# A change to a kernel

A Trainium2 kernel in Tile. Each change is traced through the code before it is run; then its result is given, and at the end why.

## The inputs

From the reference program:

~~~python
D_MODEL = 1024
BATCH = 1
SEQ = 256
DEPTH = 2
HEAD_DIM = 64
EPS = 1e-6
S5_WIDTH = 256
S5_GROUP = 16
S5_GROUPS = S5_WIDTH // S5_GROUP
S5_STATE = 64
CONV_WIDTH = D_MODEL - S5_WIDTH
CONV_HEADS = CONV_WIDTH // HEAD_DIM
CONV_K = 3
IN_EVEN = S5_WIDTH + 3 * CONV_WIDTH
MOBA_HEADS = 4
NSA_HEADS = 12
NSA_KV_HEADS = 2
NSA_GROUP = NSA_HEADS // NSA_KV_HEADS
MOBA_W = MOBA_HEADS * HEAD_DIM
NSA_W = NSA_HEADS * HEAD_DIM
KV_W = NSA_KV_HEADS * HEAD_DIM
IN_ODD = 3 * MOBA_W + NSA_W + 6 * KV_W + 3 * NSA_HEADS
MOBA_BLOCK = 256
MOBA_TOPK = 3
CMP_BLOCK = 32
CMP_STRIDE = 16
CMP_HIDDEN = 256
SEL_BLOCK = 64
SEL_TOPK = 8
WINDOW = 512
Q_BLOCK = 64
FORCED_SCORE = 1e4
N_GROUPS = 4
EXPERTS_PER_GROUP = 4
N_EXPERTS = N_GROUPS * EXPERTS_PER_GROUP
EXPERT_TOPK = 2
EXPERT_FF = 256
kernel_name = 'hybrid_s5_conv_moba_nsa_hmoe'
~~~

The reference program's inputs, by name, type and shape:

~~~text
x: float32 [1, 256, 1024]
ev_norm_mix: float32 [1, 1024]
ev_w_in: float32 [1, 1024, 2560]
ev_w_out: float32 [1, 1024, 1024]
s5_lam_re: float32 [1, 16, 64]
s5_lam_im: float32 [1, 16, 64]
s5_log_dt: float32 [1, 16]
s5_b_re: float32 [1, 16, 64, 16]
s5_b_im: float32 [1, 16, 64, 16]
s5_c_re: float32 [1, 16, 16, 64]
s5_c_im: float32 [1, 16, 16, 64]
s5_d: float32 [1, 256]
s5_w_glu: float32 [1, 256, 256]
conv_w: float32 [1, 3, 768]
conv_b: float32 [1, 768]
od_norm_mix: float32 [1, 1024]
od_w_in: float32 [1, 1024, 2340]
od_w_out: float32 [1, 1024, 1024]
moba_q_norm: float32 [1, 64]
moba_k_norm: float32 [1, 64]
nsa_q_norm: float32 [1, 64]
nsa_kcmp_norm: float32 [1, 64]
nsa_ksel_norm: float32 [1, 64]
nsa_kwin_norm: float32 [1, 64]
cmp_pe_k: float32 [1, 32, 64]
cmp_w1_k: float32 [1, 2048, 256]
cmp_w2_k: float32 [1, 256, 64]
cmp_pe_v: float32 [1, 32, 64]
cmp_w1_v: float32 [1, 2048, 256]
cmp_w2_v: float32 [1, 256, 64]
moe_norm: float32 [2, 1024]
moe_w_group: float32 [2, 1024, 4]
moe_b_group: float32 [2, 4]
moe_w_expert: float32 [2, 1024, 16]
moe_b_expert: float32 [2, 16]
moe_w_gate: float32 [2, 16, 1024, 256]
moe_w_up: float32 [2, 16, 1024, 256]
moe_w_down: float32 [2, 16, 256, 1024]
~~~

## The kernel

This version passes the check below. Parts that the changes do not touch are left out, as marked.

~~~python
import math
from contextlib import ExitStack
import concourse.bass as bass
import concourse.tile as tile
from concourse import mybir
from concourse._compat import with_exitstack
F32 = mybir.dt.float32
F32R = mybir.dt.float32r
BF = mybir.dt.bfloat16
I32 = mybir.dt.int32
AF = mybir.ActivationFunctionType
OP = mybir.AluOpType
AX = mybir.AxisListType
EPS = 1e-6
RND = 12582912.0
LOG2E = 1.4426950408889634
LN2H, LN2L = 0.693359375, -2.12194440e-4
EXPC = (1 / 720, 1 / 120, 1 / 24, 1 / 6, 0.5, 1.0, 1.0)
NEG = -1e30
P = 128
_CST = {}
_SML = {}
_S5 = {}
def _table(d, items):
    o = 0
    for n, w in items:
        d[n] = (o, w)
        o += w
    return o
NCST = _table(_CST, [("tri", 128), ("iota", 64), ("cmask", 128), ("m01", 32), ("blk", 128), ("rep", 192), ("bm", 6), ("first", 16)])
NSM0 = 8 * 3 + 12 + 32 + 128
NSML = _table(_SML, [("ldt", 8), ("lr", 8), ("li", 8), ("trig", 12), ("gcol", 32), ("ident", 128),
                     ("d", 2), ("cw", 18), ("cb", 6), ("gain", 6),
                     ("rb", 40), ("wr", 320), ("pe", 32), ("w2", 256)])
NS5 = _table(_S5, [("b", 256), ("c", 256), ("glu", 512)])
KN = dict(w0=10, w1=6, w2=9, w3=4, ord='T0 S3 C1 M3 E2 Q V-1 D', lo="v" * 14 + "ppvvpppvv" + "p" * 13, y1=3, y3=3, y4=2, y5=3, y7=2, y6=1, yc1=1, yc2=2, yc3=1, qh=9, qa=4, q0=2, ahead=3, dp=(1, 3, 5, 7, 9, 11, 13))
OD_SLABS = [(0, 512), (512, 292), (804, 512), (1316, 512), (1828, 512)]
@with_exitstack
def tile_trunk(ctx: ExitStack, tc: tile.TileContext, x, cst, sml, s5c, ev_w_in, ev_w_out, od_w_in, od_w_out,
               cw1k, cw1v, w_gate, w_up, w_down, out, stop=9):
    nc = tc.nc
    pe, ve, ac, po, sy = nc.tensor, nc.vector, nc.scalar, nc.gpsimd, nc.sync
    cpool = ctx.enter_context(tc.tile_pool(name="consts", bufs=1))
    ring = ctx.enter_context(tc.tile_pool(name="ring", bufs=10))
    big = ctx.enter_context(tc.tile_pool(name="big", bufs=1))
    psum = ctx.enter_context(tc.tile_pool(name="psum", bufs=2, space=bass.MemoryType.PSUM))
    def ps(tag, shape, dt=F32):
        return psum.tile(shape, dt, name=tag, tag=tag, bufs={"acc": 3, "mm": 2, "tp": 2, "o": 1}[tag])
    ctx.enter_context(tc.manual_schedule())
    h = big.tile([P, 2, 1024], F32, name="h")
    S = cpool.tile([P, NSML], F32, name="sml")
    C = cpool.tile([P, NCST], F32, name="cst")
    sy.dma_start(S[:, :NSM0], sml[:, :NSM0])
    for t in range(2):
        sy.dma_start(h[:, t], x[t * P:(t + 1) * P, :])
    def cs(n):
        o, w = _CST[n]
        return C[:, o:o + w]
    def sm(n):
        o, w = _SML[n]
        return S[:, o:o + w]
    ident = sm("ident")
    zero = cpool.tile([P, P], BF, name="zero")
    ve.memset(zero, 0.0)
    spare = cpool.tile([P, 1], F32, name="spare")
    ve.memset(spare, 1.0)
    gcol = sm("gcol").rearrange("p (i c) -> p i c", i=4)
    def slab():
        return ring.tile([P, 2048], F32, name="slab")
    def load_ev(i, parts=1):
        out = []
        for k in range(2):
            s = slab().rearrange("p (i n) -> p i n", i=2)
            n = 2 // parts
            for m in range(parts):
                o = 4 * i + 2 * k + m * n
                sy.dma_start(s[:, m * n:(m + 1) * n], ev_w_in[o:o + n].rearrange("i p n -> p i n"))
            out += [s[:, m].rearrange("p (c n) -> p c n", c=8) for m in range(2)]
        return out
    def load_od(i):
        off, n = OD_SLABS[i]
        out = []
        for k in range(2):
            s = slab()[:, :4 * n]
            sy.dma_start(s, bass.AP(tensor=od_w_in.tensor, offset=od_w_in.offset + off * 1024 + k * 4 * n,
                                    ap=[[8 * n, P], [1, 4 * n]]))
            out.append(s.rearrange("p (c n) -> p c n", c=4))
        return out
    def load_out(src):
        out = []
        for k in range(4):
            s = slab().rearrange("p (c n) -> p c n", c=2)
            sy.dma_start(s, src[k * 2 * P:(k + 1) * 2 * P, :].rearrange("(c p) n -> p c n", p=P))
            out += [s[:, 0], s[:, 1]]
        return out
    def load_expert(l, e, s=None):
        out = []
        for m in range(2):
            v = (slab() if s is None else s[m]).rearrange("p (k c n) -> p k c n", k=2, c=4)
            for k, w in enumerate((w_gate, w_up)):
                sy.dma_start(v[:, k], w[l, e].rearrange("(p c) f -> p c f", c=8)[:, 4 * m:4 * m + 4])
            out.append(v)
        return out
    def load_down(l, e):
        out = []
        for k in range(2):
            s = slab().rearrange("p (c n) -> p c n", c=2)
            sy.dma_start(s, w_down[l, e + k].rearrange("(p c) d -> p c d", c=2))
            out.append(s)
        return out
    MAGIC = float(0x5F3759DF)
    half = [slice(0, 64), slice(64, 128)]
    def rsq2(pool, y, v, shape, eng=None):
        e = eng or ve
        t = [pool.tile(list(shape), F32, name=f"rsq{i}_{len(shape)}_{shape[-1]}", bufs=2) for i in range(2)]
# ... lines 116 to 125 left out
    def sumsq(ss, t):
        junk = big.tile([P, 1024], BF, name="junk")
        ac.activation(junk, h[:, t], AF.Square, accum_out=ss[:, t:t + 1])
    def rstd(ss, eng=None):
        if eng is ac:
            rs, e = big.tile([P, 2], F32, name="rs", bufs=2), [big.tile([P, 2], F32, name=f"rt{i}", bufs=2) for i in range(2)]
            ve.tensor_scalar(ss, ss, 1.0 / 1024, EPS, op0=OP.mult, op1=OP.add)
            ac.activation(e[0], ss, AF.Sqrt)
            ve.reciprocal(rs, e[0])
            ve.tensor_tensor(e[1], rs, rs, op=OP.mult)
            ve.scalar_tensor_tensor(e[1], e[1], -0.5, ss, op0=OP.mult, op1=OP.mult)
            ve.scalar_tensor_tensor(rs, e[1], 1.5, rs, op0=OP.add, op1=OP.mult)
            return rs
        rs = big.tile([P, 2], F32, name="rs", bufs=2)
        (eng or ve).tensor_scalar(ss, ss, 1.0 / 1024, EPS, op0=OP.mult, op1=OP.add)
        rsq2(big, rs, ss, (P, 2), eng)
        return rs
    def new_ss():
        return big.tile([P, 2], F32, name="ss", bufs=2)
    def split(hi, lo, src, eng=None):
        ac.activation(hi, src, AF.Copy)
        (eng or ve).tensor_tensor(lo, src, hi.bitcast(F32), op=OP.subtract)
    def copy(i, o, s):
        if i % 2:
            ac.activation(o, s, AF.Copy)
        else:
            ve.tensor_copy(o, s)
    def col(v, c):
        return v.rearrange("k (p c) -> k c p", c=8)[:, c]
    def h_T(i):
        xh = big.tile([P, 8, 256], F32R, name="xh")
        xl = big.tile([P, 8, 256], F32R, name="xl")
# ... lines 158 to 174 left out
    def warm(n):
        p = ps("tp", [P, 512])
        for _ in range(n):
            pe.matmul(p.rearrange("p (a n) -> p a n", a=4), zero, zero[:, None, :].to_broadcast([P, 4, P]), start=True,
                      stop=True)
    def late_consts():
        nonlocal identb, trib, cmaskb, onesb, wr
        identb = cpool.tile([P, P], BF, name="identb")
        po.tensor_copy(identb, ident)
        trib = cpool.tile([P, P], BF, name="trib")
        po.tensor_copy(trib, cs("tri"))
        cmaskb = cpool.tile([P, P], BF, name="cmaskb")
        po.tensor_copy(cmaskb, cs("cmask"))
        onesb = cpool.tile([P, P], BF, name="onesb")
        po.memset(onesb, 1.0)
        o = _SML["wr"][0]
        wr = S[:, o:o + 400]
# ... lines 192 to 195 left out
    def even():
        wb = 5
        with tc.tile_pool(name="even", bufs=1, reuse_waits="tile") as sp:
            order = [("u", 0), ("u", 1)] + [(k, j) for j in range(6) for k in ("xc", "gc", "gb")]
            W, slabs = {}, {}
            def weights(i):
                if i < 20:
                    wh = sp.tile([P, 8, P], F32R, name="w", bufs=wb)
                    wl = sp.tile([P, 8, P], F32R, name="w", bufs=wb)
                    split(wh, wl, slabs[i // 4][i % 4], po if i > 15 and i % 2 else ve)
                    W[i] = [wh, wl]
# ... lines 207 to 219 left out
            xh, xl, more = h_T(0)
            def mm(i, c0, c1):
                if c0 == 0:
                    W[i].append(ps("mm" if i > 1 else "acc", [P, 256]))
                wh, wl, p = W[i]
                for c in range(c0, c1):
                    for n, (a, b) in enumerate(((wh, xh), (wh, xl), (wl, xh))):
                        pe.matmul(p, a[:, c], b[:, c], start=(c == 0 and n == 0), stop=(c == 7 and n == 2))
                return p
# ... lines 229 to 237 left out
            rB = sp.tile([P, 2, 256], F32, name="rB")
            yh = big.tile([P, 8, 256], F32R, name="yh")
            yl = big.tile([P, 8, 256], F32R, name="yl")
            uT = sp.tile([P, 2, 256], F32, name="uT")
            z = sp.tile([P, 258], F32, name="z")
# ... lines 243 to 248 left out
            for i, (k, j) in enumerate(order):
# ... lines 250 to 255 left out
                        pr = ps("tp", [P, 256])
# ... lines 257 to 265 left out
                elif k == "xc":
                    st["xc"] = sp.tile([P, 256], F32, name="xc")
                    tt(st["xc"], p, rB[:, 1], op=OP.mult)
                elif k == "gc":
                    tt(z[:, 2:], p, st["xc"], op=OP.mult)
                    cv = sp.tile([P, 256], F32, name="cv")
# ... lines 272 to 277 left out
                else:
                    y = sp.tile([P, 256], F32, name="yb")
                    tt(y, p, st["cv"], op=OP.mult)
                    split(yh[:, 2 + j], yl[:, 2 + j], y)
                if i == 18:
                    dense = Dense(lambda: sp.tile([P, 1024], F32R, name="w", bufs=wb), 1024,
# ... lines 284 to 292 left out
    class Dense:
        def __init__(s, alloc, n, units, yh, yl, pool):
            s.alloc, s.n, s.units, s.yh, s.yl, s.pool, s.W, s.done = alloc, n, units, yh, yl, pool, {}, 0
        def weights(s, k):
            while s.done < min(k, len(s.units)):
                _, v, o = s.units[s.done]
                wh, wl = s.alloc(), s.alloc()
                ac.activation(wh, v[:, o:o + s.n], AF.Copy)
                (po if s.done in s.pool else ve).tensor_tensor(wl, v[:, o:o + s.n], wh.bitcast(F32), op=OP.subtract)
                s.W[s.done] = wh, wl
                s.done += 1
        def mm(s, i, t, acc, first, last):
            c = s.units[i][0]
            wh, wl = s.W[i]
            for m, (a, b) in enumerate(((s.yh, wh), (s.yl, wh), (s.yh, wl))):
                for f in range(s.n // 512):
                    pe.matmul(acc[t, f], a[:, c, t * P:(t + 1) * P], b[:, f * 512:(f + 1) * 512],
                              start=(first and m == 0), stop=(last and m == 2))
# ... lines 311 to 323 left out
        def add(s, t, acc):
            for f in range(s.n // 512):
                o = s.units[-1][2] if s.n == 512 else f * 512
                v = h[:, t, o:o + 512]
                ve.tensor_tensor(v, v, acc[t, f], op=OP.add)
    class S5:
        def __init__(s, sp):
            s.sp = sp
        def first(s):
            sp = s.sp
            s.T = T = lambda n, shape=(P, 8), dt=F32: sp.tile(list(shape), dt, name=n)
# ... lines 335 to 359 left out
        def prep(s):
            sp, T = s.sp, s.T
            s.cw = cw = sp.tile([P, NS5], F32, name="s5c")
# ... lines 363 to 369 left out
            def mad(o, a, c, b):
                ts(q_, a, c, None, op0=OP.mult)
                tt(o, q_, b, op=OP.add)
# ... lines 373 to 418 left out
            A = [None] + [T(f"s5a{i}", (P, 2, 8)) for i in range(1, 5)]
# ... lines 420 to 439 left out
            def cmul(o, a, b):
                tt(x1, a, b2(b[:, 0]), op=OP.mult)
                tt(x2, a, b2(b[:, 1]), op=OP.mult)
                tt(o[:, 0], x1[:, 0], x2[:, 1], op=OP.subtract)
                tt(o[:, 1], x1[:, 1], x2[:, 0], op=OP.add)
# ... lines 445 to 449 left out
            def wide(o, v, c):
                for r in range(2):
                    tt(w1[:, r], v[:, r], bc(c[:, 0]), op=OP.mult)
                    tt(w2[:, r], v[:, r], bc(c[:, 1]), op=OP.mult)
                tt(o[:, 0], w1[:, 0], w2[:, 1], op=OP.subtract)
                tt(o[:, 1], w1[:, 1], w2[:, 0], op=OP.add)
# ... lines 456 to 481 left out
        def shuffle(s, uT):
            sp = s.sp
            s.uT = uT
            uS = sp.tile([P, 2, 4, 64], F32, name="uS")
            ve.tensor_copy(uS, uT.rearrange("p i (c s) -> p i s c", s=4))
            s.u4 = u4 = sp.tile([P, 9, 64], F32, name="u4")
            ve.memset(u4[:, 8], 0.0)
            for k in range(4):
                for m in range(4):
                    sy.dma_start(u4[32 * k:32 * k + 32, m:8:4], uS[32 * m:32 * m + 32, :, 3 - k])
        def spread(s, v, i):
            Z = s.Z[i % 2]
            for q in range(2):
                sl, o = slice(64 * q, 64 * q + 64), slice(16 * q, 16 * q + 16)
                copy(q, Z[sl, :, :, o].rearrange("p r a h -> p (r a) h"), v[sl].rearrange("p r a h -> p (r a) h"))
            return Z
        def steps(s):
# ... lines 499 to 501 left out
            def rows(r):
                for q in range(2):
                    sl, o = slice(64 * q, 64 * q + 64), slice(16 * q, 16 * q + 16)
                    copy(q, s.Bk[sl, :, :, o], s.Bc[sl, :, r].rearrange("p k a h -> p a k h"))
# ... lines 506 to 510 left out
                    p = ps("tp", [P, 4, P])
# ... lines 512 to 522 left out
            Z = [s.spread(s.Bc[:, l], l) for l in range(2)]
# ... lines 524 to 534 left out
            pk = [ps("tp", [P, 4, P]) for _ in range(2)]
            def lag(l):
                for i in range(2):
                    f = lambda v: v[:, 4 * i:4 * i + 4].rearrange("p a h -> p (a h)")
                    pe.matmul(pk[i][:, l], f(Z[l][:, 0]), f(Cb[:, 0]), start=True, stop=False)
                    pe.matmul(pk[i][:, l], f(Z[l][:, 1]), f(Cb[:, 1]), start=False, stop=True)
# ... lines 541 to 547 left out
                ve.tensor_tensor(s.K[:, i], pk[i], cs("blk")[:, None, :].to_broadcast([P, 4, P]), op=OP.mult)
# ... lines 549 to 574 left out
            w12 = sp.tile([P, 2, 8, 7, 8], F32, name="s5v", tag="s5ET")
# ... lines 576 to 586 left out
        def finish(s):
            sp = s.sp
            u4 = s.uT.rearrange("p i (c s) -> p i s c", s=4)
            yT = sp.tile([P, 2, 256], F32, name="s5yT", tag="uS")
            p = [ps("tp", [P, 4, 64]) for _ in range(2)]
# ... lines 592 to 595 left out
            for t in range(4):
                Z = s.OZ[t] if t < 2 else s.spread(s.Oc[:, t], t)
# ... lines 598 to 606 left out
        def gated(s, yh, yl):
            sp, yT = s.sp, s.yT
            glu = s.glu.rearrange("p (k m) -> p k m", k=2)
            for m in range(2):
                p = ps("tp", [P, 256])
                for k in range(2):
                    pe.matmul(p, glu[:, k, m * P:(m + 1) * P], yT[:, k], start=(k == 0), stop=(k == 1))
                sg = sp.tile([P, 256], F32, name="s5g", tag=f"s5w{m + 1}")
                ac.activation(sg, p, AF.Sigmoid)
                ve.tensor_tensor(sg, sg, yT[:, m], op=OP.mult)
                split(yh[:, m], yl[:, m], sg)
    def odd():
        with tc.tile_pool(name="odd", bufs=1, reuse_waits="tile") as sp:
            T = lambda n, shape, dt=F32, bufs=1, tag=None: sp.tile(list(shape), dt, name=n, bufs=bufs, tag=tag or n)
# ... lines 621 to 632 left out
            def work():
                for j in list(jobs):
                    if next(j, jobs) is jobs:
                        jobs.remove(j)
# ... lines 637 to 642 left out
            def prep(q):
                if q < 36:
                    s, o, n = pieces[order[q // 4]]
                    if s not in slabs:
                        slabs[s] = load_od(s)
                    v = slabs[s][q % 4 // 2][:, 2 * (q % 2):2 * (q % 2) + 2, o:o + n]
                    w = [wtile()[:, :2 * n].rearrange("p (c n) -> p c n", c=2) for _ in range(2)]
                    split(w[0], w[1], v, po if KN['lo'][q] == 'p' else ve)
                    W[q] = w
# ... lines 652 to 662 left out
                            p = ps("mm", [P, 2, 256])
# ... lines 664 to 674 left out
            def quanta(n):
                for _ in range(n):
                    quantum()
            fl = big.tile([P, 2, 16, 64], F32, name="fl", tag="yh")
# ... lines 679 to 691 left out
            def head_rms(i):
                sq = T("sq", (P, 2, 4, 64), tag="hn", bufs=3)
                s, r = T("hss", (P, 2, 4), bufs=2), T("hrs", (P, 2, 4), bufs=2)
                for t in range(2):
                    ac.activation(sq[:, t], heads(acc[i][t]), AF.Square, scale=rs[:, t:t + 1])
                tr(s[:, :, :, None], sq, axis=AX.X, op=OP.add)
                po.tensor_scalar(s, s, 1.0 / 64, EPS, op0=OP.mult, op1=OP.add)
                rsq2(sp, r, s, (P, 2, 4), po)
                po.tensor_tensor(r, r, rs[:, :, None].to_broadcast([P, 2, 4]), op=OP.mult)
                return r
            kS = [T(f"kS{m}", (P, 2, 2, 256), F32R) for m in range(2)]
            kmS = [T(f"kmS{m}", (P, 4, 256), F32R) for m in range(2)]
            def keys(i):
# ... lines 705 to 707 left out
                N = []
# ... lines 709 to 716 left out
                    p = ps("tp", [P, 2, 2, P])
# ... lines 718 to 741 left out
                p = ps("tp", [P, 2, 2, P])
# ... lines 743 to 757 left out
            def plain_values(i):
                o = vm if i == 8 else vsw.rearrange("p t b n -> p t (b n)")
                for t in range(2):
                    ac.activation(o[:, t], acc[i][t][:, 0:256], AF.Copy, scale=rs[:, t:t + 1])
                if i == 2:
                    for t in range(2):
                        ac.activation(gates[:, t].rearrange("p b k g -> p (b k g)"), acc[2][t][:, 256:292], AF.Sigmoid,
                                      scale=rs[:, t:t + 1])
                yield
            E = big.tile([P, 2048], F32, name="early", tag="yl")
# ... lines 768 to 782 left out
                    p = ps("tp", [P, 2, 2, P])
# ... lines 784 to 796 left out
                p = ps("tp", [P, 2, P])
# ... lines 798 to 801 left out
                p = ps("tp", [P, P])
# ... lines 803 to 814 left out
                p = ps("tp", [P, 512])
# ... lines 816 to 868 left out
                p = ps("tp", [P, 2, 2, P])
# ... lines 870 to 878 left out
            U = [{} for _ in units]
            ready = set()
            O = {}
            def shape(u):
                g, t, k = units[u]
                if g > 5:
                    return [(0, 0), (1, 0)], 256, (t + 1) * P
                if t == 0:
                    return [(0, 0), (0, 1), (1, 0), (1, 1)], P, P
                return [(k, 0), (k, 1)], 256, 256
# ... lines 889 to 904 left out
            def maxima(u):
                parts, w, nk = shape(u)
                mx = U[u]["m"] = T("mx", (P, 4), bufs=3)[:, :len(parts)]
                tr(mx[:, :, None], U[u]["s"].rearrange("p (q n) -> p q n", n=w)[:, :, :nk], axis=AX.X, op=OP.max,
                   negate=True)
            def exps(u):
                parts, w, nk = shape(u)
                su, pr = T("su", (P, 4), bufs=3)[:, :len(parts)], T("pr", (P, 512), bufs=3)
                for q in range(len(parts)):
                    ac.activation(pr[:, q * nk:(q + 1) * nk], U[u]["s"][:, q * w:q * w + nk], AF.Exp,
                                  bias=U[u]["m"][:, q:q + 1], accum_out=su[:, q:q + 1])
                U[u].update(su=su, pr=pr)
# ... lines 917 to 932 left out
            def turned(u):
                parts, w, nk = shape(u)
                n = len(parts) * nk
                p, pT = ps("tp", [P, 512]), T("pT", (P, 512), bufs=3)
                for c in range(n // P):
                    pe.transpose(p[:, c * P:(c + 1) * P], U[u]["pr"][:, c * P:(c + 1) * P], ident)
                ac.activation(pT[:, :n], p[:, :n], AF.Copy)
                U[u]["pT"] = pT
            def values(u):
# ... lines 942 to 960 left out
                if t == 1:
                    if g < 6:
                        for k in range(2):
                            pe.matmul(o[half[k]], vpad[:, k, g], pcT[g][:, k], start=False, stop=True,
                                      skip_group_check=True, tile_position=(0, 64 * k))
                    c = (2 + g) % 8
                    split(yh[:, c], yl[:, c], o)
# ... lines 968 to 972 left out
            for j in range(16):
                for i in range(2):
                    pe.matmul(ph[half[i]], fl[:, i, j], w1[i][j // 8][:, j % 8], start=(j == 0), stop=(j == 15),
                              tile_position=(0, 64 * i))
                if j % 4 == 3:
                    work()
            jobs.append(compressed(ph))
            quanta(KN['qa'])
            yh = big.tile([P, 8, 256], F32R, name="yh")
            yl = big.tile([P, 8, 256], F32R, name="yl")
            dense, nd = None, 0
            for i in range(-3, nu + 1):
                for c in KN['ord'].split():
                    if c == 'Q':
                        quanta(1 + KN['q0'] if i == -3 else 1)
                    elif c == 'D':
                        if dense and nd < 8 and nd in ready:
                            dense.weights(nd + KN['ahead'])
                            for t in range(2):
                                dense.mm(nd, t, low, nd == 0, nd == 7)
                            nd += 1
                    else:
# ... lines 995 to 997 left out
                if nq == 36 and not dense and not jobs:
# ... lines 999 to 1002 left out
                    dense.weights(2)
                    low = {(t, 0): ps("mm", [P, 512]) for t in range(2)}
            while nd < 8:
                dense.weights(nd + KN['ahead'])
                for t in range(2):
                    dense.mm(nd, t, low, nd == 0, nd == 7)
                nd += 1
            for t in range(2):
# ... lines 1011 to 1014 left out
    def moe(l, out_of):
        with tc.tile_pool(name=f"moe{l}", bufs=1, reuse_waits="tile") as sp:
            T = lambda n, shape, dt=F32, bufs=1: sp.tile(list(shape), dt, name=n, bufs=bufs)
            tt, ts, tr, stt = ve.tensor_tensor, ve.tensor_scalar, ve.tensor_reduce, ve.scalar_tensor_tensor
            gcl = gcol[:, 2 + l]
            xT = big.tile([P, 8, 256], F32, name="xT", tag="yh")
            xh = big.tile([P, 2, 8, P], F32R, name="xh")
            xl = big.tile([P, 2, 8, P], F32R, name="xl")
            Gs = T("Gs", (P, 2, 192), F32R)
            po.memset(Gs.bitcast(F32), 0.0)
            L = T("L", (P, 2, 20))
            rb = sm("rb").rearrange("p (l n) -> p l n", l=2)[:, l]
            ss = new_ss()
            p = ps("mm", [P, 2, 96])
            for t in range(2):
                q = [ps("acc", [P, 4, P]) for k in range(2)]
                for k in range(2):
                    for c in range(4):
                        pe.transpose(q[k][:, c], col(h[:, t], 4 * k + c), ident)
                sumsq(ss, t)
                for k in range(2):
                    copy(t * k, xT[:, 4 * k:4 * k + 4, t * P:(t + 1) * P], q[k])
            for t in range(2):
                for c in range(8):
                    o = 20 * (8 * l + c)
                    pe.matmul(p[:, t], xT[:, c, t * P:(t + 1) * P], wr[:, o:o + 96], start=(c == 0), stop=(c == 7))
            rs = rstd(ss, ac)
            for t in range(2):
                ve.scalar_tensor_tensor(L[:, t], p[:, t, 0:20], rs[:, t:t + 1], rb, op0=OP.mult, op1=OP.add)
                v = h[:, t].rearrange("k (p c) -> k c p", c=8)
                ac.activation(xh[:, t], v, AF.Copy)
                po.tensor_tensor(xl[:, t], v, xh[:, t].bitcast(F32), op=OP.subtract)
            gl = L[:, :, 0:4]
            el = L[:, :, 4:20].rearrange("p t (g e) -> p t g e", g=4)
            v5 = L.rearrange("p t (s i) -> p (t s) i", i=4)
            vi = v5[:, :, :, None].to_broadcast([P, 10, 4, 4])
            vj = v5[:, :, None, :].to_broadcast([P, 10, 4, 4])
            beat = T("beat", (P, 10, 4, 2, 4))
            tt(beat[:, :, :, 1], vj, vi, op=OP.is_equal)
            tt(beat[:, :, :, 0], vj, vi, op=OP.is_gt)
            tt(beat[:, :, :, 1], beat[:, :, :, 1],
               cs("first").rearrange("p (i j) -> p i j", i=4)[:, None].to_broadcast([P, 10, 4, 4]), op=OP.mult)
            rank = T("rank", (P, 2, 5, 4))
            tr(rank.rearrange("p t s i -> p (t s) i")[:, :, :, None], beat, axis=AX.XY, op=OP.add)
            og = T("og", (P, 2, 4))
            ts(og, rank[:, :, 0], 0.5, None, op0=OP.is_lt)
            re = rank[:, :, 1:5]
            ogb = og[:, :, :, None].to_broadcast([P, 2, 4, 4])
            M = T("M", (P, 2, 4, 4), BF)
            for t in range(2):
                stt(M[:, t], re[:, t], 1.5, ogb[:, t], op0=OP.is_lt, op1=OP.mult)
            Mf = M.rearrange("p t g e -> p t (g e)")
            warm(KN['w2'])
            pc = ps("mm", [P, 3, 16])
            pe.matmul(pc[:, 0], trib, Mf[:, 0], start=True, stop=True)
            pe.matmul(pc[:, 1], onesb, Mf[:, 0], start=True, stop=False)
            pe.matmul(pc[:, 1], trib, Mf[:, 1], start=False, stop=True)
            for t in range(2):
                pe.matmul(pc[:, 2], onesb, Mf[:, t], start=(t == 0), stop=(t == 1))
            sl = T("sl", (P, 2, 16))
            ve.scalar_tensor_tensor(sl, pc[:, 0:2], 1.0, Mf, op0=OP.add, op1=OP.mult)
            Pm = T("Pm", (P, 2, 16, 64), F32R)
            def places(g):
                for t in range(2):
                    tt(Pm[:, t, 4 * g:4 * g + 4], sl[:, t, 4 * g:4 * g + 4, None].to_broadcast([P, 4, 64]),
                       cs("iota")[:, None, :].to_broadcast([P, 4, 64]), op=OP.is_equal)
            places(0)
            nmax = T("nmax", (P, 1), I32)
            tr(nmax, pc[:, 2], axis=AX.X, op=OP.max)
            gm, ge = T("gm", (P, 2, 1)), T("ge", (P, 2, 4))
            tr(gm, gl, axis=AX.X, op=OP.max)
            tt(ge, gl, gm.to_broadcast([P, 2, 4]), op=OP.subtract)
            O = T("O", (P, 2, 2, 4, 4))
            for t in range(2):
                stt(O[:, 0, t], re[:, t], 0.5, ogb[:, t], op0=OP.is_lt, op1=OP.mult)
            tt(O[:, 1], M, O[:, 0], op=OP.subtract)
            Of = O.rearrange("p k t g e -> p k t (g e)")
            ov, m = T("ov", (P, 2, 2, 16)), T("m", (P, 2, 2))
            tt(ov, Of, L[:, None, :, 4:20].to_broadcast([P, 2, 2, 16]), op=OP.mult)
            tr(m[:, :, :, None], ov, axis=AX.X, op=OP.add)
            w = T("w", (P, 4, 2))
            tt(w[:, 0], m[:, 1], m[:, 0], op=OP.subtract)
            ac.activation(ge, ge, AF.Exp)
            ac.activation(w[:, 0], w[:, 0], AF.Exp)
            places(1)
            tr(w[:, 1, :, None], ge, axis=AX.X, op=OP.add)
            ts(w[:, 2], w[:, 0], 1.0, None, op0=OP.add)
            tt(w[:, 1], w[:, 1], w[:, 2], op=OP.mult)
            ve.reciprocal(w[:, 2], w[:, 1])
            tt(w[:, 3], w[:, 2], w[:, 0], op=OP.mult)
            tt(ov, Of, w[:, 2:4, :, None].to_broadcast([P, 2, 2, 16]), op=OP.mult)
            Gf = T("G", (P, 2, 16))
            tt(Gf, ov[:, 0], ov[:, 1], op=OP.add)
            for o, v in ((0, Gf), (32, rs[:, :, None])):
                n = v.shape[2]
                ve.tensor_copy(Gs[:, :, o:o + n], v)
                tt(Gs[:, :, o + n:o + 2 * n], v, Gs[:, :, o:o + n].bitcast(F32), op=OP.subtract)
            gs, rsl = T("gs", (P, 8)), T("rsl", (P, 8))
            PT = T("PT", (P, 8, 2, P), F32R)
            pair = lambda t, j: Pm[:, t, 2 * j:2 * j + 2].rearrange("p e s -> p (e s)")
            def gates():
                p = ps("tp", [P, 512])
                for j in range(8):
                    for t in range(2):
                        pe.matmul(p[:, 34 * j:34 * j + 192], pair(t, j), Gs[:, t], start=(t == 0), stop=(t == 1))
                for k in range(2):
                    v = p[64 * k:64 * k + 64]
                    d = bass.AP(tensor=v.tensor, offset=v.offset + k, ap=[v.ap[0], [36, 8], [16, 2]])
                    tr(gs[64 * k:64 * k + 64, :, None], d, axis=AX.X, op=OP.add)
                d = bass.AP(tensor=p.tensor, offset=p.offset + 32, ap=[p.ap[0], [34, 8], [1, 2]])
                tr(rsl[:, :, None], d, axis=AX.X, op=OP.add)
                tt(gs, gs, rsl, op=OP.mult)
            xgs = {}
            def gather(g, c0, c1):
                if c0 == 0:
                    xgs[g] = T("xg", (P, 8, 256), bufs=2)
                for c in range(c0, c1):
                    if c % 2 == 0:
                        p = ps("tp", [P, 2, 256])
                    n = 0
                    for v in (xh, xl):
                        for t in range(2):
                            pe.matmul(p[:, c % 2], v[:, t, c], Pm[:, t, 4 * g:4 * g + 4].rearrange("p e s -> p (e s)"),
                                      start=(n == 0), stop=(n == 3))
                            n += 1
                    for d in (c - 1, c) if c % 2 else ():
                        if c % 4 == 1:
                            ac.activation(xgs[g][:, d], p[:, d % 2], AF.Copy, scale=gcl[:, d:d + 1])
                        else:
                            ts(xgs[g][:, d], p[:, d % 2], gcl[:, d:d + 1], None, op0=OP.mult)
            def ptrans(g):
                p = ps("tp", [P, 2, 2, P])
                for jj in range(2):
                    for t in range(2):
                        pe.transpose(p[:, jj, t], pair(t, 2 * g + jj).bitcast(F32), ident)
                ac.activation(PT[:, 2 * g:2 * g + 2], p, AF.Copy)
            wgu, wd, pgu, ys = {}, {}, {}, {}
            def loads(j):
                if j not in wgu:
                    wgu[j] = [load_expert(l, 2 * j + k) for k in range(2)]
                if j:
                    wd[j - 1] = load_down(l, 2 * j - 2)
            def up(j):
                pgu[j] = p = ps("mm", [P, 2, 256])
                for c in range(8):
                    for k in range(2):
                        o = (2 * (j % 2) + k) * 64
                        pe.matmul(p[64 * k:64 * k + 64], xgs[j // 2][:, c, o:o + 64], wgu[j][k][c // 4][:, :, c % 4],
                                  start=(c == 0), stop=(c == 7), tile_position=(0, 64 * k))
            def act(j):
                p = pgu.pop(j)
                si = T("si", (P, 256), bufs=2)
                ac.activation(si, p[:, 0], AF.Silu, scale=rsl[:, j:j + 1])
                a = T("act", (P, 2, P), bufs=2)
                ve.scalar_tensor_tensor(a, p[:, 1].rearrange("k (p c) -> k c p", c=2), gs[:, j:j + 1],
                                        si.rearrange("k (p c) -> k c p", c=2), op0=OP.mult, op1=OP.mult)
                return a
            def turn(j, a):
                pt = ps("tp", [P, 2, P])
                for c in range(2):
                    pe.transpose(pt[:, c], a[:, c], ident)
                aT = T("aT", (P, 2, P), bufs=2)
                ve.tensor_copy(aT, pt)
                return aT
            def down(j, f):
                if f == 0:
                    ys[j] = [big.tile([P, 2, 512], F32R, name=n + "p", tag=n) for n in ("yh", "yl")]
                py = ps("acc" if f else "o", [P, 512])
                for c in range(2):
                    for k in range(2):
                        pe.matmul(py[half[k]], aT[:, c, half[k]], wd[j][k][:, c, f * 512:(f + 1) * 512],
                                  start=(c == 0), stop=(c == 1), tile_position=(0, 64 * k))
                split(ys[j][0][:, f], ys[j][1][:, f], py)
            def scatter(j, f):
                yh, yl = ys[j]
                q = [ps("acc", [P, 512]) for t in range(2)]
                for n, v in enumerate((yh, yl)):
                    for t in range(2):
                        pe.matmul(q[t], PT[:, j, t], v[:, f], start=(n == 0), stop=(n == 1))
                for t in range(2):
                    v = h[:, t, f * 512:(f + 1) * 512]
                    tt(v, v, q[t], op=OP.add)
                    if out_of and j == 7:
                        sy.dma_start(out[t * P:(t + 1) * P, f * 512:(f + 1) * 512], v)
            warm(KN['w3'])
            loads(0)
            loads(1)
            wgu[2] = [load_expert(l, 4 + k, [T(f"slab{k}{m}", (P, 2048)) for m in range(2)]) for k in range(2)]
            gather(0, 0, 4)
            for g in (2, 3):
                places(g)
            gather(0, 4, 8)
            gates()
            ptrans(0)
            up(0)
            cnt = nc.values_load(nmax[0:1, 0:1], min_val=0, max_val=256)
            with tc.If(cnt > 64):
                overflow(sp, l, xT, sl, Gf, rs, T("xg", (P, 8, 256), bufs=2))
            a = act(0)
            for j in range(8):
                g = j // 2
                if j < 6:
                    loads(j + 2)
                elif j == 6:
                    wd[7] = load_down(l, 14)
                if j < 7:
                    up(j + 1)
                aT = turn(j, a)
                if j:
# ... lines 1224 to 1227 left out
                if more:
                    gather(g + 1, 0, 4)
                down(j, 0)
                if j:
                    scatter(j - 1, 1)
                down(j, 1)
                if more:
                    gather(g + 1, 4, 8)
                elif g < 3:
                    ptrans(g + 1)
            scatter(7, 0)
            scatter(7, 1)
    def overflow(sp, l, xT, sl, Gf, rs, xfree):
        T = lambda n, shape, dt=F32, bufs=1: sp.tile(list(shape), dt, name=n, bufs=bufs)
        tt = ve.tensor_tensor
        G2 = T("G2", (P, 2, 16))
        ve.scalar_tensor_tensor(G2, sl, 65.0, Gf, op0=OP.is_ge, op1=OP.mult)
        tt(G2, G2, rs[:, :, None].to_broadcast([P, 2, 16]), op=OP.mult)
        for c in range(8):
            ve.tensor_scalar(xT[:, c], xT[:, c], gcol[:, 2 + l, c:c + 1], None, op0=OP.mult)
        with tc.For_i(0, 16, 1) as e:
            fw = [big.tile([P, 2048], F32, name="fw0", tag="yl"), xfree.rearrange("p c n -> p (c n)")]
            for k, src in enumerate((w_gate, w_up)):
                po.dma_start(fw[k], src[l, bass.ds(e, 1)].rearrange("o (p c) f -> (o p) (c f)", c=8))
            aTs = []
            for t in range(2):
                p = ps("acc", [P, 2, 256])
                for k in range(2):
                    for c in range(8):
                        pe.matmul(p[:, k], xT[:, c, t * P:(t + 1) * P], fw[k][:, c * 256:(c + 1) * 256],
                                  start=(c == 0), stop=(c == 7))
                si = T("si", (P, 256), bufs=2)
                ac.activation(si, p[:, 0], AF.Silu, scale=rs[:, t:t + 1])
                act = T("act", (P, 2, P), bufs=2)
                ve.scalar_tensor_tensor(act, p[:, 1].rearrange("k (p c) -> k c p", c=2),
                                        G2[:, t, bass.ds(e, 1)], si.rearrange("k (p c) -> k c p", c=2),
                                        op0=OP.mult, op1=OP.mult)
                pt = ps("tp", [P, 2, P])
                for c in range(2):
                    pe.transpose(pt[:, c], act[:, c], ident)
                aT = T("aT", (P, 2, P), bufs=2)
                ve.tensor_copy(aT, pt)
                aTs.append(aT)
            fd = big.tile([P, 2048], F32, name="fd", tag="yl")
            po.dma_start(fd, w_down[l, bass.ds(e, 1)].rearrange("o (p c) d -> (o p) (c d)", c=2))
            for t in range(2):
                for f in range(2):
                    py = ps("acc", [P, 512])
                    for c in range(2):
                        pe.matmul(py, aTs[t][:, c], fd[:, c * 1024 + f * 512:c * 1024 + (f + 1) * 512],
                                  start=(c == 0), stop=(c == 1))
                    v = h[:, t, f * 512:(f + 1) * 512]
                    tt(v, v, py, op=OP.add)
# ... lines 1281 to 1285 left out
    if stop > 3:
        moe(1, True)
    if stop in (1, 3):
        for t in range(2):
            sy.dma_start(out[t * P:(t + 1) * P, :], h[:, t])
def _layout(i):
    import numpy as np
    f = {k: np.asarray(v) for k, v in i.items()}
    z = np.float32
    k = np.arange(P)
    cst = np.zeros((P, NCST), z)
    def put(a, table, name, v):
        o, w = table[name]
        a[:, o:o + w] = np.asarray(v, z).reshape(P, w)
    put(cst, _CST, "tri", k[:, None] < k[None, :])
    put(cst, _CST, "iota", np.broadcast_to(1 + np.arange(64), (P, 64)))
    put(cst, _CST, "cmask", np.where(k[None, :] <= k[:, None], 0.0, NEG))
    t = k[:, None, None] + 128 * np.arange(2)[None, :, None]
    n = np.arange(16)[None, None, :]
    put(cst, _CST, "m01", (16 * n + 31 <= t) & (n < 15))
    put(cst, _CST, "blk", k[:, None] // 32 == k[None, :] // 32)
    put(cst, _CST, "first", np.broadcast_to((np.arange(4)[None, :] < np.arange(4)[:, None]).ravel(), (P, 16)))
    m = np.arange(192)[None, :]
    put(cst, _CST, "rep", k[:, None] == 64 + 32 * (m // 96) + m % 16)
    put(cst, _CST, "bm", k[:, None] // 16 == np.arange(6)[None, :])
    sml = np.zeros((P, NSML), z)
    qp = lambda v: v.reshape(8, 2, 64).transpose(1, 2, 0)
    put(sml, _SML, "ident", np.eye(P))
    trig = [(0.0, -1 / 3628800), (1 / 362880, 1 / 40320), (-1 / 5040, -1 / 720), (1 / 120, 1 / 24), (-1 / 6, -0.5),
            (1.0, 1.0)]
    put(sml, _SML, "trig", np.broadcast_to(np.array(trig).ravel(), (P, 12)))
    put(sml, _SML, "lr", qp(f["s5_lam_re"][0]))
    put(sml, _SML, "li", qp(f["s5_lam_im"][0]))
    put(sml, _SML, "ldt", qp(np.broadcast_to(f["s5_log_dt"][0][:, None], (16, 64))))
    put(sml, _SML, "d", f["s5_d"][0].reshape(2, P).T)
    put(sml, _SML, "cw", f["conv_w"][0].reshape(3, 6, P).transpose(2, 0, 1))
    put(sml, _SML, "cb", f["conv_b"][0].reshape(6, P).T)
    put(sml, _SML, "gain", np.stack([np.tile(f[n_][0], 2) for n_ in (
        "moba_q_norm", "moba_k_norm", "nsa_q_norm", "nsa_kcmp_norm", "nsa_ksel_norm", "nsa_kwin_norm")], 1))
    put(sml, _SML, "rb", np.broadcast_to(np.concatenate([f["moe_b_group"], f["moe_b_expert"]], 1).ravel(), (P, 40)))
    wr = np.concatenate([f["moe_w_group"], f["moe_w_expert"]], 2)
    put(sml, _SML, "wr", wr.reshape(2, P, 8, 20).transpose(1, 0, 2, 3))
    put(sml, _SML, "pe", np.stack([f[n_][0].reshape(16, P).T for n_ in ("cmp_pe_k", "cmp_pe_v")], 1))
    put(sml, _SML, "w2", np.stack([f[n_][0].reshape(2, P, 64).transpose(1, 0, 2)
                                   for n_ in ("cmp_w2_k", "cmp_w2_v")], 1))
    s5c = np.zeros((P, NS5), z)
    for nm, perm in (("b", (0, 1, 2)), ("c", (0, 2, 1))):
        v = np.stack([f[f"s5_{nm}_{r}"][0].transpose(perm).reshape(8, 2, 64, 16) for r in ("re", "im")])
        put(s5c, _S5, nm, v.transpose(2, 3, 0, 1, 4))
    put(s5c, _S5, "glu", f["s5_w_glu"][0].reshape(2, P, 256).transpose(1, 0, 2))
    gns = np.stack([f["ev_norm_mix"][0], f["od_norm_mix"][0], f["moe_norm"][0], f["moe_norm"][1]])
    put(sml, _SML, "gcol", gns.reshape(4, P, 8).transpose(1, 0, 2))
    ec = [np.arange(256)] + [b + 128 * j + k for j in range(6) for b in (256, 1792, 1024)]
    ev = f["ev_w_in"][0][:, np.concatenate(ec)].reshape(P, 8, 20, P).transpose(2, 0, 1, 3).reshape(20, P, 1024)
    heads = np.concatenate([768 + (kv * 6 + g) * 64 + np.arange(64) for g in range(6) for kv in range(2)])
    oc = np.concatenate([np.arange(a, b) for a, b in ((1536, 1920), (2048, 2176), (1920, 2048), (2176, 2340))]
                        + [heads, np.arange(768)])
    ow = f["od_w_in"][0][:, oc].reshape(P, 8, 2340)
    od = np.concatenate([ow[:, :, o:o + n_].ravel() for o, n_ in OD_SLABS])
    rows = np.concatenate([256 + (kv * 6 + g) * 64 + np.arange(64) for g in range(6) for kv in range(2)]
                          + [np.arange(256)])
    evo = f["ev_w_out"][0][np.concatenate([np.arange(256, 1024), np.arange(256)])]
    return {"x": f["x"][0], "cst": cst, "sml": sml, "s5c": s5c, "ev_w_in": ev, "ev_w_out": evo,
            "od_w_in": od, "od_w_out": f["od_w_out"][0][rows], "cw1k": f["cmp_w1_k"][0],
            "cw1v": f["cmp_w1_v"][0], "w_gate": f["moe_w_gate"], "w_up": f["moe_w_up"],
            "w_down": f["moe_w_down"]}
def kernel(**inputs):
# ... lines 1353 to 1357 left out
    for name, a in _layout(inputs).items():
        a = np.ascontiguousarray(a)
        arrays[f"in_{name}_dram"] = a
        args.append(nc.dram_tensor(f"in_{name}_dram", a.shape, mybir.dt.from_np(a.dtype), kind="ExternalInput").ap())
    args.append(nc.dram_tensor("out_0_dram", (256, 1024), F32, kind="ExternalOutput").ap())
# ... lines 1363 to 1367 left out
~~~

## The check

Each version is built for the chip and then run in the instruction-level simulator with its race detector on. The run must end, and the outputs must be finite and agree with the reference within bounds. A version can fail by a data race, a semaphore race, a deadlock, NaN or inf, wrong values, a read of memory that it has not written, or a refusal by the build. The simulator fills memory that was never written with NaN and refuses most reads of bytes that still belong to an earlier tile. Tile gives a tile its slot at its first write; tiles of one tag take their slots in the order in which the code first writes them, while other ready work may be reordered; a deadlock over slots is found when the kernel is built.

## Change 1, to the kernel above

~~~diff
--- before.py
+++ after.py
@@ -27,7 +27,7 @@
         d[n] = (o, w)
         o += w
     return o
-NCST = _table(_CST, [("tri", 128), ("iota", 64), ("cmask", 128), ("m01", 32), ("blk", 128), ("rep", 192), ("bm", 6), ("first", 16)])
+NCST = _table(_CST, [("tri", 128), ("iota", 64), ("cmask", 128), ("m01", 32), ("blk", 128), ("rep", 192), ("bm", 6), ("first", 16), ("sel", 20)])
 NSM0 = 8 * 3 + 12 + 32 + 128
 NSML = _table(_SML, [("ldt", 8), ("lr", 8), ("li", 8), ("trig", 12), ("gcol", 32), ("ident", 128),
                      ("d", 2), ("cw", 18), ("cb", 6), ("gain", 6),
@@ -1025,25 +1025,31 @@
             L = T("L", (P, 2, 20))
             rb = sm("rb").rearrange("p (l n) -> p l n", l=2)[:, l]
             ss = new_ss()
-            p = ps("mm", [P, 2, 96])
+            part, pT = ps("mm", [P, 2, P]), T("pT", (P, 2, P))
             for t in range(2):
                 q = [ps("acc", [P, 4, P]) for k in range(2)]
                 for k in range(2):
                     for c in range(4):
                         pe.transpose(q[k][:, c], col(h[:, t], 4 * k + c), ident)
                 sumsq(ss, t)
+                v = h[:, t].rearrange("k (p c) -> k c p", c=8)
+                if t == 0:
+                    ac.activation(xh[:, t], v, AF.Copy)
                 for k in range(2):
                     copy(t * k, xT[:, 4 * k:4 * k + 4, t * P:(t + 1) * P], q[k])
+                if t:
+                    rs = rstd(ss, ac)
+                    ac.activation(xh[:, t], v, AF.Copy)
+                po.tensor_tensor(xl[:, t], v, xh[:, t].bitcast(F32), op=OP.subtract)
+            p = ps("tp", [P, 2, 32])
             for t in range(2):
                 for c in range(8):
-                    o = 20 * (8 * l + c)
-                    pe.matmul(p[:, t], xT[:, c, t * P:(t + 1) * P], wr[:, o:o + 96], start=(c == 0), stop=(c == 7))
-            rs = rstd(ss, ac)
-            for t in range(2):
+                    o, g = 20 * (8 * l + c), 32 * (c % 4)
+                    pe.matmul(part[g:g + 32, t], wr[:, o:o + 32], xT[:, c, t * P:(t + 1) * P], start=(c < 4), stop=(c > 3),
+                              tile_position=(0, g))
+                ve.tensor_copy(pT[:, t], part[:, t])
+                pe.matmul(p[:, t, 0:20], pT[:, t], cs("sel"), start=True, stop=True)
                 ve.scalar_tensor_tensor(L[:, t], p[:, t, 0:20], rs[:, t:t + 1], rb, op0=OP.mult, op1=OP.add)
-                v = h[:, t].rearrange("k (p c) -> k c p", c=8)
-                ac.activation(xh[:, t], v, AF.Copy)
-                po.tensor_tensor(xl[:, t], v, xh[:, t].bitcast(F32), op=OP.subtract)
             gl = L[:, :, 0:4]
             el = L[:, :, 4:20].rearrange("p t (g e) -> p t g e", g=4)
             v5 = L.rearrange("p t (s i) -> p (t s) i", i=4)
@@ -1081,34 +1087,33 @@
             places(0)
             nmax = T("nmax", (P, 1), I32)
             tr(nmax, pc[:, 2], axis=AX.X, op=OP.max)
-            gm, ge = T("gm", (P, 2, 1)), T("ge", (P, 2, 4))
-            tr(gm, gl, axis=AX.X, op=OP.max)
-            tt(ge, gl, gm.to_broadcast([P, 2, 4]), op=OP.subtract)
-            O = T("O", (P, 2, 2, 4, 4))
-            for t in range(2):
-                stt(O[:, 0, t], re[:, t], 0.5, ogb[:, t], op0=OP.is_lt, op1=OP.mult)
-            tt(O[:, 1], M, O[:, 0], op=OP.subtract)
-            Of = O.rearrange("p k t g e -> p k t (g e)")
-            ov, m = T("ov", (P, 2, 2, 16)), T("m", (P, 2, 2))
-            tt(ov, Of, L[:, None, :, 4:20].to_broadcast([P, 2, 2, 16]), op=OP.mult)
-            tr(m[:, :, :, None], ov, axis=AX.X, op=OP.add)
-            w = T("w", (P, 4, 2))
-            tt(w[:, 0], m[:, 1], m[:, 0], op=OP.subtract)
-            ac.activation(ge, ge, AF.Exp)
-            ac.activation(w[:, 0], w[:, 0], AF.Exp)
-            places(1)
-            tr(w[:, 1, :, None], ge, axis=AX.X, op=OP.add)
-            ts(w[:, 2], w[:, 0], 1.0, None, op0=OP.add)
-            tt(w[:, 1], w[:, 1], w[:, 2], op=OP.mult)
-            ve.reciprocal(w[:, 2], w[:, 1])
-            tt(w[:, 3], w[:, 2], w[:, 0], op=OP.mult)
-            tt(ov, Of, w[:, 2:4, :, None].to_broadcast([P, 2, 2, 16]), op=OP.mult)
-            Gf = T("G", (P, 2, 16))
-            tt(Gf, ov[:, 0], ov[:, 1], op=OP.add)
-            for o, v in ((0, Gf), (32, rs[:, :, None])):
-                n = v.shape[2]
-                ve.tensor_copy(Gs[:, :, o:o + n], v)
-                tt(Gs[:, :, o + n:o + 2 * n], v, Gs[:, :, o:o + n].bitcast(F32), op=OP.subtract)
+            O, Gf = T("O", (P, 2, 2, 4, 4)), T("G", (P, 2, 16))
+            def gate_values():
+                gm, ge = T("gm", (P, 2, 1)), T("ge", (P, 2, 4))
+                tr(gm, gl, axis=AX.X, op=OP.max)
+                tt(ge, gl, gm.to_broadcast([P, 2, 4]), op=OP.subtract)
+                for t in range(2):
+                    stt(O[:, 0, t], re[:, t], 0.5, ogb[:, t], op0=OP.is_lt, op1=OP.mult)
+                tt(O[:, 1], M, O[:, 0], op=OP.subtract)
+                Of = O.rearrange("p k t g e -> p k t (g e)")
+                ov, m = T("ov", (P, 2, 2, 16)), T("m", (P, 2, 2))
+                tt(ov, Of, L[:, None, :, 4:20].to_broadcast([P, 2, 2, 16]), op=OP.mult)
+                tr(m[:, :, :, None], ov, axis=AX.X, op=OP.add)
+                w = T("w", (P, 4, 2))
+                tt(w[:, 0], m[:, 1], m[:, 0], op=OP.subtract)
+                ac.activation(ge, ge, AF.Exp)
+                ac.activation(w[:, 0], w[:, 0], AF.Exp)
+                tr(w[:, 1, :, None], ge, axis=AX.X, op=OP.add)
+                ts(w[:, 2], w[:, 0], 1.0, None, op0=OP.add)
+                tt(w[:, 1], w[:, 1], w[:, 2], op=OP.mult)
+                ve.reciprocal(w[:, 2], w[:, 1])
+                tt(w[:, 3], w[:, 2], w[:, 0], op=OP.mult)
+                tt(ov, Of, w[:, 2:4, :, None].to_broadcast([P, 2, 2, 16]), op=OP.mult)
+                tt(Gf, ov[:, 0], ov[:, 1], op=OP.add)
+                for o, v in ((0, Gf), (32, rs[:, :, None])):
+                    n = v.shape[2]
+                    ve.tensor_copy(Gs[:, :, o:o + n], v)
+                    tt(Gs[:, :, o + n:o + 2 * n], v, Gs[:, :, o:o + n].bitcast(F32), op=OP.subtract)
             gs, rsl = T("gs", (P, 8)), T("rsl", (P, 8))
             PT = T("PT", (P, 8, 2, P), F32R)
             pair = lambda t, j: Pm[:, t, 2 * j:2 * j + 2].rearrange("p e s -> p (e s)")
@@ -1201,12 +1206,13 @@
             loads(1)
             wgu[2] = [load_expert(l, 4 + k, [T(f"slab{k}{m}", (P, 2048)) for m in range(2)]) for k in range(2)]
             gather(0, 0, 4)
-            for g in (2, 3):
+            gather(0, 4, 8)
+            up(0)
+            gate_values()
+            for g in (1, 2, 3):
                 places(g)
-            gather(0, 4, 8)
             gates()
             ptrans(0)
-            up(0)
             cnt = nc.values_load(nmax[0:1, 0:1], min_val=0, max_val=256)
             with tc.If(cnt > 64):
                 overflow(sp, l, xT, sl, Gf, rs, T("xg", (P, 8, 256), bufs=2))
@@ -1305,6 +1311,7 @@
     put(cst, _CST, "m01", (16 * n + 31 <= t) & (n < 15))
     put(cst, _CST, "blk", k[:, None] // 32 == k[None, :] // 32)
     put(cst, _CST, "first", np.broadcast_to((np.arange(4)[None, :] < np.arange(4)[:, None]).ravel(), (P, 16)))
+    put(cst, _CST, "sel", k[:, None] % 32 == np.arange(20)[None, :])
     m = np.arange(192)[None, :]
     put(cst, _CST, "rep", k[:, None] == 64 + 32 * (m // 96) + m % 16)
     put(cst, _CST, "bm", k[:, None] // 16 == np.arange(6)[None, :])
~~~

### Trace

1. The diff, hunk by hunk.
 - `_CST` gains `("sel", 20)`, so `NCST` goes from 694 to 714 and tile `cst` widens by 80 bytes a partition.
 - The `moe` router: `p` of tag "mm" becomes `part` ([P,2,P], tag "mm") plus SBUF `pT`, and a `p` of tag "tp" ([P,2,32]). Weights become the stationary operand in four 32-column tiles. The `xh`/`xl` writes and `rstd` move earlier.
 - The gate arithmetic moves into `gate_values()`, and `places(1)` leaves it. `O` and `Gf` stay outside.
 - The call order becomes gather, gather, `up(0)`, `gate_values()`, places 1 to 3, `gates()`, `ptrans(0)`.
 - `_layout` puts `sel`.

2. The constant. `k[:, None] % 32 == np.arange(20)[None, :]` has shape (128,20), which `put` reshapes to (P,20) at columns 694 to 713. At that line `k` is still `np.arange(P)`. Row 32g+e holds a one at column e for e<20, and rows with e from 20 to 31 are zero. The DRAM tensor takes `a.shape`, so it widens with `NCST`. The DMA that fills `C` is in a left-out part; nothing printed limits it to the old width.

3. Router operands. `o = 20 * (8 * l + c)` is at most 300, and 300+32=332 lies within the 400 columns of `wr`. Columns 20 to 31 of a slice are the next chunk's weights, or `pe` values past column 320. `_layout` fills both with finite numbers, so the zero rows of `sel` remove them without a NaN. The K dimension is 128 on both sides: `wr[:, o:o+32]` is [128,32] and `xT[:, c, ...]` is [128,128], both F32. The output is [32,128], which fits `part[g:g+32, t]`.

4. Do the `start` flags lose a partial sum? For t=0, c=0 starts at g=0, c=1 at 32, c=2 at 64, c=3 at 96. Then c=4 returns to g=0 with start false and stop true, and c=7 ends at g=96. The Trainium skill, in "PSUM — Partial Sum Buffer", states that a first matmul clears bits over one bank times the quadrants written, and that groups in different quadrants of a bank are independent. So the start at quadrant 1 leaves quadrant 0's bits set, and c=4 adds. At t=1 the starts clear the bits of the same bank again, but only bits: `part[:, 0]` is complete and its data stays. `part` takes 1024 bytes, within one bank.

5. Tile position. Output start partitions 0, 32, 64, 96 equal the column in `tile_position=(0, g)`, and the operands start at partition 0. The Trainium skill's "TensorE: Matmul & The Clock Gate" asks for exactly that match. All four use one row tile (K=128), so the warning about different row tiles sharing a bank does not apply; column tiles may share it.

6. The reduction. `ve.tensor_copy(pT[:, t], part[:, t])` reads 128 partitions, all written: four quadrants of 32. One PSUM input and an SBUF fp32 output are legal. Then `pe.matmul(p[:, t, 0:20], pT[:, t], cs("sel"))` computes, for token m and column e, the sum over g of part[32g+e, m]. Quadrant g holds chunks g and g+4, so the sum is over all eight chunks, as the old loop gave. `L` reads only `0:20`, so the unwritten columns 20 to 31 are never read.

7. Can PE and VectorE meet in one bank? The `p` matmul for t=0 needs `pT[:, 0]`, hence the copy; the t=1 writes to `part` follow that matmul on PE. The second `p` matmul may come while VectorE reads `p[:, 0]`; both are accesses to one tile's bank, which the dependency tracking orders. The second `start=True` leaves the data of `p[:, 0]` intact.

8. Slots. "mm" has two: `part`, then `pc`, then `pgu[0]` in the slot of `part`, whose last reader is the t=1 copy. The next, `pgu[1]`, needs `pc` released: its readers `sl` and `nmax` precede `up(0)` in the code. "tp" has two: `p`, the `warm` tile, then gather's tiles. Gather's first one needs the `L` reads of `p`, which precede `M`, `pc` and `Pm`, so no cycle. "acc" has three: t=0 takes two, t=1 takes the third and the first again, released by `copy(0, ...)` on VectorE at t=0.

9. The early `xh`. Is anything of the older `xh` tile still to be read? The h_T tile with that tag is read by matmuls of `even` and `odd`, earlier in the code, so the slot wait points backwards. The reads are `h[:, t]`, unchanged until `scatter`. At t=0 the ACT copy precedes the pool subtract; at t=1 it follows `rstd`.

10. `rstd` runs when t=1, after `sumsq(ss, 0)` and `sumsq(ss, 1)`. Both columns of `ss` are written before the in-place `tensor_scalar`. The Sqrt on ACT waits for VectorE, which waits for `sumsq` and for the transposes behind its copies, all earlier on their queues. `copy(t * k, ...)` for t=1, k=1 is an ACT copy and precedes the Sqrt. No loop of waits forms. `rs` is bound before `L`.

11. Moved gate code. Between old and new places, who needs `Gs`, `Gf`, `O`? `gather(0, ...)` reads `xh`, `xl`, `Pm[:, t, 0:4]` and `gcl`; `places(0)` has written that part. `up(0)` reads `xgs[0]` and `wgu[0]`, from the completed gather and `loads(0)`. `gates()` reads `Gs` and every `Pm` pair 0 to 7; `gate_values()` and `places` 1 to 3 both come before it. `overflow` reads `Gf` and `rs`, later still. `ptrans(0)` uses pairs 0 and 1, experts 0 to 3.

12. Names. Inside `gate_values`, `w`, `m`, `ov`, `Of`, `o`, `v`, `n`, `gm`, `ge` are local; none printed later needs them from outside. `O` and `Gf` are only mutated, so closure lookup works. `g` in the router loop is an ordinary variable, and the inner functions take `g` as a parameter.

13. Ring: `loads(0)` takes 4 slabs, `loads(1)` 4 plus 2 for `wd[0]`, in all 10 of 10. `wgu[2]` uses pool tiles. `up(0)` still precedes `loads(2)`, so releases come from earlier code.

14. Space, per partition, printed tiles padded to 32 bytes.
 - consts: sml 3520, cst 2880, zero 256, spare 32, four bf16 tiles 1024: 7712.
 - ring: 81920.
 - big: h, xh, xl, yh, yl 40960, junk 2048, small ones about 384: 43392.
 - moe: PT and Pm 16384, xg 16384, slabs 32768, si/act/aT 6144, Gs 1536, beat 1280, pT 1024, the rest about 1536: 77056.
 - Sum 210080 against about 212,800, a margin of about 2,700 bytes. The change adds 1024 plus 96. Tiles in left-out lines could take from that margin, but no printed line passes it.

15. Precision. The router stays in fp32 throughout and multiplying by the ones of `sel` changes only the order of the sum, so selections differ only for logits nearly equal at rounding level.

16. Weighing. No printed line gives a fault. The riskiest new access is the interleaved accumulation into `part[g:g+32, t]`, closed by `start=(c < 4), stop=(c > 3)` with one quadrant per `g`. The remaining doubt is the thin space margin and the unseen load of `C`. The forecast is that the version will pass.

Verdict before the run: it passes the check (chance of passing: 82 in 100).

### Result

The version passed the check.

## Why change 1 passed

A near version read memory that it had not written, or went out of bounds:

~~~text
RuntimeError: Attempt to read data for sbuf tensor Pm_1615 (id: 187) accessed memory that's potentially conflicting with
  - s5Z1_84 (line 334, id: 13)
~~~

From that version to this one:

~~~diff
--- before.py
+++ after.py
@@ -1210,9 +1210,8 @@
             up(0)
             gate_values()
-            places(1)
+            for g in (1, 2, 3):
+                places(g)
             gates()
             ptrans(0)
-            for g in (2, 3):
-                places(g)
             cnt = nc.values_load(nmax[0:1, 0:1], min_val=0, max_val=256)
             with tc.If(cnt > 64):
~~~

The change pulls `places(1)` out of the gate arithmetic and moves the calls for 2 and 3, while `gates()` still has `for j in range(8)` and reads `pair(t, j)`, that is `Pm[:, t, 2 * j:2 * j + 2]`: all 16 expert columns of both token tiles. Each `places(g)` writes only `4 * g:4 * g + 4`. Four calls must therefore come before `gates()` in the code. Here `places(0)` comes early and `for g in (1, 2, 3): places(g)` stands directly before `gates()`.

The near version ran `places(1)`, then `gates()` and `ptrans(0)`, and only then groups 2 and 3. From j = 4 on, `gates()` read expert columns 8 to 15 that no instruction had yet written. The message names a read of `Pm_1615` conflicting with `s5Z1_84`: those bytes still carried an earlier S5 tile. The failing instruction is not printed, but only `gates()` reads columns 8 to 15 before groups 2 and 3 are written, since `ptrans(0)` needs only pairs 0 and 1. Tile orders a read after writes that the code has already traced, so a write placed later cannot feed it. The deciding rule, that most reads of bytes still owned by an earlier tile are refused, comes from the stated check, and that this read is one of them from the message; the column ranges come from the code.

`gather(0, ...)` and `up(0)` may precede groups 1 to 3, because they use group 0 alone.

On a chip. No chip run of this version is shown, and a pass in the simulator leaves that open.

The trace in hindsight. The forecast was right. Step 11 decided it: "`gates()` reads `Gs` and every `Pm` pair 0 to 7", with `places` 1 to 3 before it. Step 8 is false at "Gather's first one needs the `L` reads of `p`": `warm(KN['w2'])` and `warm(KN['w3'])` each take a "tp" tile, so the second warm tile takes the slot of `p` and gather's first takes that of the first warm tile; still no cycle. Step 9 is false at "unchanged until `scatter`": `overflow` also adds into `h`, earlier, though after the `xh` copies. The 210080 total and the margin of about 2,700 recount. The pass settles the doubts about space and the load of `C`, which rested on left-out lines.

To carry over. When calls that fill slices of one tile are moved past its readers, list the slice each call writes and the full range each reader's loop covers, and check that every slice is written earlier in the code.
